# A change to a kernel

A Trainium2 kernel in Tile. Each change is traced through the code before it is run; then its result is given, and at the end why.

## The inputs

From the reference program:

~~~python
D_MODEL = 1024
BATCH = 1
SEQ = 256
DEPTH = 4
N_MIXERS = 3
N_RET_LAYERS = (DEPTH + 2) // 3
N_CONV_LAYERS = (DEPTH + 1) // 3
N_ATTN_LAYERS = DEPTH // 3
RET_QK_DIM = 256
RET_HEADS = D_MODEL // RET_QK_DIM
RET_V_DIM = 2 * RET_QK_DIM
RET_CHUNK = 128
RET_ROPE_BASE = 10000.0
RET_QK_WIDTH = RET_HEADS * RET_QK_DIM
RET_V_WIDTH = RET_HEADS * RET_V_DIM
RET_IN_WIDTH = 2 * RET_QK_WIDTH + 2 * RET_V_WIDTH
CONV_WIDTH = 31
CONV_PAD = (CONV_WIDTH - 1) // 2
ATTN_HEAD_DIM = 64
ATTN_HEADS = D_MODEL // ATTN_HEAD_DIM
DILATION_GROUPS = ((128, 1), (512, 4), (2048, 16))
N_ATTN_GROUPS = len(DILATION_GROUPS)
ATTN_IN_WIDTH = N_ATTN_GROUPS * 3 * ATTN_HEADS * ATTN_HEAD_DIM
ROPE_THETA = 500000.0
ROT_DIM = ATTN_HEAD_DIM // 4
FFN_HIDDEN = -(-8 * D_MODEL // (3 * 256)) * 256
RMS_EPS = 1e-6
LN_EPS = 1e-5
MASK_VALUE = -1e30
DEPTH_2 = 2
N_META = 16
EPS = 1e-6
A_HEADS = 4
A_WIDTH = D_MODEL
A_HEAD_DIM = A_WIDTH // A_HEADS
A_CHUNK = 64
B_WIDTH = D_MODEL
B_BLOCKS = 8
def setup_inputs(seed=0):
    out = dict(first_inputs(seed))
    for name, value in second_inputs(seed + 1).items():
        if name != "x":
            out[name + "_2"] = value
    return out
def setup_inputs(seed=0):
    import zlib
    import numpy as np
    out = dict(_drawn_inputs(seed))
    spreads = {}
    factors = {'mlstm_norm_2': 4.501,
     'lru_conv_b_2': 8.0,
     'lru_b_r_2': 200.0,
     'lru_b_i_2': 64.0,
     'c_lambda_2': 8.0,
     'c_subln_2': 20.739,
     'norm_mlp_2': 2.836,
     'lru_w_r_2': 3.277}
    for name, (base, spread) in spreads.items():
        noise = np.random.default_rng([zlib.crc32(name.encode()), seed]).standard_normal(out[name].shape)
        drawn = base * np.exp(spread * noise) if base else spread * noise
        out[name] = __import__('jax').numpy.asarray(drawn.astype(out[name].dtype))
    for name, factor in factors.items():
        out[name] = (out[name] * factor).astype(out[name].dtype)
    return out
~~~

## The kernel

This version passes the check below. Parts that the changes do not touch are left out, as marked.

~~~python
import math
from collections import deque
from contextlib import ExitStack, contextmanager
import numpy as np
import concourse.bacc as bacc
import concourse.bass as bass
import concourse.tile as tile
from concourse import mybir
from concourse.bass_utils import run_bass_kernel_spmd
F32 = mybir.dt.float32
F32R = mybir.dt.float32r
BF16 = mybir.dt.bfloat16
AF = mybir.ActivationFunctionType
ALU = mybir.AluOpType
PSUM = bass.MemoryType.PSUM
# ... lines 16 to 49 left out
    f = np.float32
    c = {}
    c["ident"] = np.eye(128, dtype=f)
    c["ones"] = np.ones((128, 128), f)
    s = np.arange(128)
    c["tri"] = (s[:, None] <= s[None, :]).astype(f)
    inv = (1.0 / (f(10000.0) ** np.linspace(0.0, 1.0, 128, dtype=f))).astype(f)
    ang = inv[:, None] * np.arange(S, dtype=f)[None, :]
    c["rcs"] = np.stack([np.cos(ang), np.sin(ang)], 1).astype(f)
    m = np.arange(128)[:, None, None] + 128 * np.arange(2)[None, :, None]
    n = np.arange(S)[None, None, :]
    c["dp"] = np.stack([np.maximum(n - m, 0), np.maximum(m - n, 0)], 1).astype(f)
    inv = (f(500000.0) ** (-np.arange(0, 16, 2, dtype=f) / 16)).astype(f)
    perm = np.array([16 * a + 4 * i + j for j in range(4) for i in range(4) for a in range(16)])
    c["acs"] = _rope_rows(inv, perm.astype(f))
    c["ccs"] = _rope_rows(inv, np.arange(T2, dtype=f))
    mk = np.zeros((128, 2, 512), f)
    for qt in range(2):
        tq = perm[128 * qt:128 * qt + 128]
        mk[:, qt, 0:256] = np.where(np.abs(tq[:, None] - perm[None, :]) <= 64, 0.0, BIG)
        for g, dil in ((1, 4), (2, 16)):
            mk[:, qt, 128 + 128 * g:256 + 128 * g] = np.where(
                tq[:, None] % dil == tq[None, :] % dil, 0.0, BIG)
    c["amask"] = mk
    c["m32"] = (s[:, None] // 4 == np.arange(32)[None, :]).astype(f)
    c["cmask"] = np.where(s[None, :] <= s[:, None], 0.0, BIG).astype(f)
    return {k: np.ascontiguousarray(v.reshape(128, -1)) for k, v in c.items()}
def _rope_rows(inv, pos):
    f = np.float32
    ang = inv[:, None] * pos[None, :]
    cs, sn = np.cos(ang).astype(f), np.sin(ang).astype(f)
    out = np.zeros((128, 2, pos.size), f)
    out[:, 0] = 1.0
    for b in (0, 64):
        out[b:b + 8, 0] = cs
        out[b + 8:b + 16, 0] = cs
        out[b:b + 8, 1] = -sn
        out[b + 8:b + 16, 1] = sn
    return out
CSH = {k: v.shape[1] for k, v in shape_consts().items()}
SHUF = [(i + 8) % 16 if i < 16 else i for i in range(32)]
NBLK_TOTAL = 5768
LRU_B = 4
UW, RW = S + 31, S + 28
W2 = 320
class Bank:
    def __init__(self, t, name):
        self.t, self.name = t, name
    def __getitem__(self, k):
        return self.t[k]
class Times:
    def __init__(self):
        self.written = {}
    @staticmethod
    def span(ap):
        steps = [list(d) for d in ap.ap]
        o = ap.offset % steps[0][0] if steps[0][0] else ap.offset
        return o, o + sum((n - 1) * st for st, n in steps[1:] if st > 0) + 1
    def write(self, ap, t):
        a, b = self.span(ap)
        w = self.written.setdefault(ap.tensor.name, [])
        w[:] = [x for x in w if not (a <= x[0] and x[1] <= b)]
        w.append((a, b, t))
    def read(self, ap):
        w = self.written.get(ap.tensor.name)
        if not w:
            return 0.0
        a, b = self.span(ap)
        return max((x[2] for x in w if x[0] < b and a < x[1]), default=0.0)
class Engine:
    TABLE = {AF.Exp: 1, AF.Silu: 2, AF.Sigmoid: 3, AF.Sqrt: 4, AF.Gelu_apprx_tanh: 5, AF.Ln: 6}
    def __init__(self, kern, engine, kind):
        self.kern, self.engine, self.kind = kern, engine, kind
        self.clock = 0.0
        self.table = 0
    def cost(self, name, out, ins, args, more):
        n = out.free_size()
        if name in ("activation", "tensor_reduce", "tensor_tensor_reduce"):
            n = max([n] + [i.free_size() for i in ins])
        psum = any(i.space == PSUM for i in ins)
# ... lines 130 to 145 stand in the diff
            k = self.kern
            ap = [x for x in list(args) + list(kw.values()) if isinstance(x, bass.AP)]
            outs = [kw[x] for x in ("out", "accum_out") if x in kw]
            if "out" not in kw:
                outs.append(args[0])
            ins = [x for x in ap if not any(x is o for o in outs)]
            t = max([self.clock, k.lead * k.now] + [k.times.read(x) + 0.12 for x in ins])
            t += self.cost(name, outs[0] if "out" in kw else args[0], ins, list(args) + list(kw.values()), "accum_out" in kw)
            self.clock = t
            for o in outs:
                k.times.write(o, t)
            for x in ins:
                if x.space == PSUM:
                    tag = x.tensor.name.split("_")[0]
                    k.bank_free[tag] = max(k.bank_free.get(tag, 0.0), t)
            return f(*args, **kw)
        return call
class Kern:
    def __init__(self, nc, tc, ctx, ap, stop_after=None):
        self.nc, self.tc, self.ap = nc, tc, ap
        self.stop_after = stop_after
        P = lambda name, bufs, **kw: ctx.enter_context(tc.tile_pool(name=name, bufs=bufs, **kw))
        self.cp = P("const", 1)
        self.rawp = P("raw", 3)
        self.hip = P("hi", 7)
        self.lop = P("lo", 7)
        self.bk = P("bk", 1)
        self.sm = P("sm", 6)
        self.psp = P("ps", 1, space=PSUM)
        self.free = deque(f"b{i}" for i in range(8))
        self.keys = []
        self.nblk = 0
        self.q_hi, self.q_lo, self.raw = {}, {}, {}
        self.n_dma = 0
        self.n_split = 0
        self.nq = ap["w"].shape[0] * 2
        self.bg = []
        self.locks = {}
        self.now = 0.0
        self.times = Times()
        self.bank_free = {}
        self.ve, self.sc, self.gp = (Engine(self, e, n) for e, n in
                                     ((nc.vector, "v"), (nc.scalar, "s"), (nc.gpsimd, "g")))
        self.idle = False
        self.keep = 2
        self.feeder = None
        self.hold = -1
        self.lg = None
        self.lead = 1
    @contextmanager
    def phase(self, nhid):
        with ExitStack() as e:
            P = lambda name, bufs: e.enter_context(self.tc.tile_pool(name=name, bufs=bufs))
            self.hidp, self.wk, self.w1 = P("hid", max(nhid, 1)), P("wk", 2), P("w1", 1)
            self.keep = 2
            yield
    PD, PS = 5, 4
    def _load(self, n):
        t = self.rawp.tile([128, 2048], F32, name="raw", tag="raw")
        for a in range(n):
            c = slice(2048 // n * a, 2048 // n * (a + 1))
            self.nc.sync.dma_start(out=t[:, c], in_=self.ap["w"][self.n_dma][:, c])
        self.raw[self.n_dma] = t.rearrange("p (a b) -> p a b", a=2)
        self.n_dma += 1
    def _advance(self, q):
        while self.n_dma < self.nq // 2 and self.n_dma * 2 <= q + self.PD:
            self._load(1)
        while self.n_split < self.nq and self.n_split <= q + min(self.PS, q + 1):
            i = self.n_split
            src = self.raw[i // 2][:, i % 2]
            hi = self.hip.tile([128, 1024], F32R, name="hi", tag="hi")
            lo = self.lop.tile([128, 1024], F32R, name="lo", tag="lo")
            n = 2 if i == 0 else 1
            for a in range(n):
                c = slice(1024 // n * a, 1024 // n * (a + 1))
                self.sc.copy(hi[:, c], src[:, c])
                self.ve.tensor_tensor(lo[:, c], src[:, c], hi[:, c].bitcast(F32), ALU.subtract)
            self.q_hi[i], self.q_lo[i] = hi, lo
            if i % 2:
                self.raw.pop(i // 2)
            self.n_split += 1
    def blk(self, name, layer, r0, c0, n=1):
        q, pos = divmod(self.nblk, 8)
        assert pos + n <= 8
        if pos == 0:
            if self.nblk != self.hold:
                self._advance(q)
            self.q_hi.pop(q - 2, None)
            self.q_lo.pop(q - 2, None)
        for j in range(n):
            self.keys.append((name, layer, r0, c0 + 128 * j))
        self.nblk += n
        a, b = pos * 128, (pos + n) * 128
        return self.q_hi[q][:, a:b], self.q_lo[q][:, a:b]
    def pe(self, out, ins, cost):
# ... lines 241 to 247 stand in the diff
        n = rhs.shape[-1]
        if cost is not None:
            pass
# ... lines 251 to 257 stand in the diff
        self.nc.tensor.matmul(out, lhsT, rhs, start=start, stop=stop, skip_group_check=True)
    def tr(self, out, in_, ident):
        self.pe(out, (in_,), 0.11)
        self.nc.tensor.transpose(out, in_, ident)
    def w(self, *aps):
        return max([self.times.read(x.t if isinstance(x, Bank) else x) for x in aps]) + 0.05 - self.now
    def mmB(self, out, w, xk, start, stop):
        hi, lo = w
        xh, xl = xk
        self.mm(out, hi, xh, start, False)
        self.mm(out, hi, xl, False, False)
        self.mm(out, lo, xh, False, stop)
        self.pump()
    def mmA(self, out, w, xk, start, stop):
        hi, lo = w
        xh, xl = xk
        self.mm(out, xh, hi, start, False)
        self.mm(out, xh, lo, False, False)
        self.mm(out, xl, hi, False, stop)
        self.pump()
    def warm(self, n):
        w = self.q_hi[(self.nblk - 1) // 8]
        b = self.bank()
        for _ in range(n):
            self.nc.tensor.matmul(b[:, :S], w[:, :128], w[:, :S], start=True, stop=True, skip_group_check=True)
        self.rel(b)
    def bank(self):
        while not self.free:
            self.force()
        n = self.free.popleft()
        return Bank(self.psp.tile([128, 512], F32, name=n, tag=n), n)
    def rel(self, *banks):
        for b in banks:
            self.free.append(b.name)
    def need(self, n, keep=None):
        while len(self.free) < n + (0 if self.idle else self.keep if keep is None else keep):
            yield 0.3
        yield max(self.bank_free.get(b, 0.0) for b in list(self.free)[:n]) - self.now
        while len(self.free) < n:
            yield 0.3
        return [self.bank() for _ in range(n)]
    def lock(self, name, most=1):
        while self.locks.get(name, 0) >= most:
            yield 0.2
        self.locks[name] = self.locks.get(name, 0) + 1
    def unlock(self, name):
        self.locks[name] -= 1
    def spawn(self, gen, after=0.0):
        item = [gen, self.now + after]
        self.bg.append(item)
        return item
    def _step(self, item):
        try:
            wait = next(item[0]) or 0.0
            item[1] = self.now + wait
        except StopIteration:
            self.bg.remove(item)
    def pump(self):
        for item in list(self.bg):
            if item in self.bg and item[1] <= self.now:
                self._step(item)
    def force(self):
        assert self.bg
        self.idle = True
        item = min(self.bg, key=lambda i: i[1])
        self.now = max(self.now, item[1])
        self._step(item)
        self.idle = False
    def until(self, cond):
        n = 0
        while not cond():
            self.force()
            n += 1
            assert n < 10000
    def drain(self):
        self.until(lambda: not self.bg)
    def const(self, name, pool=None):
        t = (pool or self.w1).tile([128, CSH[name]], F32, name="c_" + name, tag="c_" + name)
        self.nc.scalar.dma_start(out=t, in_=self.ap["c_" + name])
        return t
# ... lines 338 to 437 left out
    def rms_stat(self, srcs, tiles, ps, w=None):
# ... lines 439 to 461 left out
    def bcast(self, rs, tiles, ps, o=0):
# ... lines 463 to 499 left out
        ps, = yield from self.need(1, 0)
# ... lines 501 to 683 left out
        ps = self.bank()
# ... lines 685 to 719 left out
    def retention(self, i, j):
# ... lines 721 to 788 left out
        def core(h):
            yield from self.lock("core")
# ... lines 791 to 801 left out
            at = self.w1.tile([128, 2, S], F32, name="at", tag="t1")
# ... lines 803 to 857 left out
            self.unlock("core")
# ... lines 859 to 878 left out
        self.post_begin(f"n{i}1", 4)
        for c in range(KD):
            for k in range(12, 16):
                self.out_mm(c, self.blk("ret_w_out", j, k * 128, c * 128), yk[k], False, k == 15)
            self.post_chunk(c)
    def ffn(self, i):
        nc = self.nc
        self.lead = 1
        hid = {}
        def evac(u, b):
            yield from self.wait_R()
            yield from self.lock("evac", 3)
            t = self.wk.tile([128, 2, S], F32, name="t1", tag="t1", bufs=3)
            pv = b[:, :2 * S].rearrange("p (a t) -> p a t", a=2)
            self.ve.tensor_tensor(t, pv, self.R[:, None, :S].to_broadcast([128, 2, S]), ALU.mult)
            self.rel(b)
            yield self.w(t)
            sg = self.wk.tile([128, S], F32, name="sg", tag="sg", bufs=3)
            self.sc.activation(sg, t[:, 0], AF.Silu)
            yield self.w(sg)
            h = self.wk.tile([128, S], F32, name="hf", tag="hf", bufs=3)
            self.ve.tensor_tensor(h, sg, t[:, 1], ALU.mult)
            hid[u] = self.splitp(h, S)
            self.unlock("evac")
        def w_in(k, u, g):
            return "ffn_w_in", i, k * 128, g * FF + u * 128
        B = [self.bank() for _ in range(4)]
        self.start_norm(S, TOK1)
        self.kouter(S, [(B[u], g * S, g == 0) for u in range(4) for g in range(2)],
                    lambda k, m: w_in(k, m // 2, m % 2))
        for u in range(4):
            self.spawn(evac(u, B[u]))
        if i == 0:
            self.spawn(self.ab_setup())
        def unit(u):
            p = self.bank()
            for g in range(2):
                for k in range(KD):
                    self.mmB(p[:, g * S:(g + 1) * S], self.blk(*w_in(k, u, g)), self.xk(k, S, u % 8 == 0), k == 0, k == KD - 1)
            self.spawn(evac(u, p))
        def out(u, c, last=False):
            self.out_mm(c, self.blk("ffn_w_out", i, u * 128, c * 128), hid[u], u == 0, last)
        nout = 0
        unit(4)
        self.out_alloc()
        for u in range(5, NU):
            unit(u)
            for _ in range(2 if u - nout > 3 else 1):
                self.until(lambda: nout in hid)
                for c in range(KD):
                    out(nout, c)
                nout += 1
        while nout < NU - 3:
            self.until(lambda: nout in hid)
            for c in range(KD):
                out(nout, c)
            nout += 1
        self.until(lambda: NU - 1 in hid)
        self.post_begin(f"n{i}3", NU - nout)
        for c in range(KD):
            for u in range(nout, NU):
                out(u, c, u == NU - 1)
            self.post_chunk(c)
    COPY, TAP = 4.0, 3.5
    def conv(self, i, j):
        nc = self.nc
        self.lead = 0
        cv = self.w1.tile([128, KD, S], F32, name="cv", tag="cv")
        K = self.w1.tile([128, S], F32, name="shift", tag="shift")
        self.bg_out = self.cp.tile([128, 8], F32, name="bg_out")
        self.ones256 = self.cp.tile([128, 1], F32, name="ones256")
        self.ve.tensor_tensor(self.bg_out, self.vec("cb_out", 0, 8), self.vec(f"n{i}1", 0, 8), ALU.mult)
        self.ve.memset(self.ones256, 1.0 / 256)
        m32 = self.const("m32")
        cwt = self.w1.tile([128, 256], F32, name="cwt")
        nc.scalar.dma_start(out=cwt, in_=self.ap["cwt"])
        ln, U = {}, {}
        done = set()
        def w_in(k, c, g):
            return "conv_w_in", j, k * 128, g * D + c * 128
# ... lines 959 to 964 stand in the diff
            self.gp.memset(u[:, S + 15:], 0.0)
            yield self.w(b)
            pv = b[:, :2 * S].rearrange("p (a t) -> p a t", a=2)
            self.ve.tensor_tensor(t, pv, self.R[:, None, :S].to_broadcast([128, 2, S]), ALU.mult)
            self.rel(b)
            sg = self.wk.tile([128, S], F32, name="sg", tag="sg")
            yield self.w(t)
            self.sc.activation(sg, t[:, 1], AF.Sigmoid, bias=self.vec("cb_in", 8 + c))
            yield self.w(sg)
# ... lines 974 to 985 stand in the diff
        def tapw(c):
            w = self.wk.tile([128, 32, 32], F32, name="ctw", tag="ctw", bufs=3)
            self.gp.tensor_tensor(w, m32[:, None, :].to_broadcast([128, 32, 32]),
                                  cwt[:, 32 * c:32 * c + 32].unsqueeze(2).to_broadcast([128, 32, 32]), ALU.mult)
            return w
        def taps():
            ws = {c: tapw(c) for c in range(2)}
            for c in range(KD):
                while c not in U or c in (KD - 3, KD - 2) and "in" not in done:
                    yield 0.3
                yield self.w(U[c], ws[c])
                b, = yield from self.need(1)
                w = ws.pop(c)
                for q in range(8):
# ... lines 1000 to 1005 stand in the diff
                yield 0.0
        def combine(c, b):
            yield self.w(b)
            if "shift" in done:
                done.add(("shifted", c))
                self.ve.scalar_tensor_tensor(out=cv[:, c], in0=b[:, :S], scalar=self.vec("cb_dw", c), in1=K,
                                             op0=ALU.add, op1=ALU.subtract)
            else:
                self.sc.activation(cv[:, c], b[:, :S], AF.Identity, bias=self.vec("cb_dw", c))
            self.rel(b)
            done.add(("all", c))
        def stats():
            while not {("all", 0), ("all", 1)} <= done:
                yield 0.3
            yield self.w(cv[:, 0:2])
            b, = yield from self.need(1)
            self.rms_stat([cv[:, 0], cv[:, 1]], TOK1, b, self.ones256)
            mu = self.small([128, 3], "ms")
            yield self.w(b)
            self.ve.tensor_copy(mu[:, :2], b[:, :2])
            yield self.w(mu)
            self.bcast(mu, TOK1, b)
            yield self.w(b)
            self.sc.copy(K, b[:, :S])
            self.rel(b)
            yield self.w(K)
            done.add("shift")
            a1 = self.w1.tile([128, S], F32, name="a1", tag="a1")
            a2 = self.w1.tile([128, S], F32, name="a2", tag="a2")
            for c in range(KD):
                while ("all", c) not in done:
                    yield 0.2
                if ("shifted", c) not in done:
                    self.ve.tensor_tensor(cv[:, c], cv[:, c], K, ALU.subtract)
                yield self.w(cv[:, c])
                sq = self.wk.tile([128, S], F32, name="csq", tag="csq")
                if c == 0:
                    self.sc.activation(a2, cv[:, c], AF.Square)
                    continue
                self.sc.activation(sq, cv[:, c], AF.Square)
                if c < KD - 1:
                    self.gp.tensor_tensor(a1, cv[:, 0] if c == 1 else a1, cv[:, c], ALU.add)
                    yield self.w(sq)
                    self.gp.tensor_tensor(a2, a2, sq, ALU.add)
                if c == KD - 2:
                    yield self.w(a2)
                    b, = yield from self.need(1, 0)
                    self.sums(b, [a1, a2], True, False)
            self.sums(b, [cv[:, KD - 1]], False, True)
            warm = self.small([128, 1], "warm")
            self.sc.activation(warm, self.ones256, AF.Silu)
            yield self.w(sq)
            self.sums(b, [None, sq], False, True)
            self.warm(12)
            m = self.small([128, 4], "lnm")
            yield self.w(b)
            self.ve.tensor_copy(m, b[:, :4])
            q = self.small([128, 2], "lnq")
            self.ve.tensor_tensor(q, m[:, 0:2], m[:, 0:2], ALU.mult)
            self.ve.scalar_tensor_tensor(out=q, in0=m[:, 2:4], scalar=LN_EPS, in1=q, op0=ALU.add, op1=ALU.subtract)
            rs = self.small([128, 2], "lnr")
            self.gp.tensor_tensor(rs, q, self.half[:, :2], ALU.pow)
            nm = self.small([128, 2], "lnn")
            self.ve.scalar_tensor_tensor(out=nm, in0=m[:, 0:2], scalar=-1.0, in1=rs, op0=ALU.mult, op1=ALU.mult)
            yield self.w(rs)
            self.bcast(rs, TOK1, b)
            yield self.w(nm)
            self.bcast(nm, TOK1, b, S)
            self.warm(18)
            yield self.w(b)
            for k in range(KD):
                yield from self.lock("act", 2)
                self.spawn(act(k, b))
                yield 0.5
        yk = []
        def act(c, b):
            t = self.wk.tile([128, S], F32, name="hf", tag="hf")
            self.ve.tensor_tensor(t, cv[:, c], b[:, :S], ALU.mult)
            self.ve.tensor_tensor(t, t, b[:, S:2 * S], ALU.add)
            yield self.w(t)
# ... lines 1086 to 1094 left out
            self.unlock("act")
# ... lines 1096 to 1124 left out
    def attention(self, i, j):
# ... lines 1126 to 1185 left out
        def unit(c, q):
# ... lines 1187 to 1189 left out
            yield from self.lock("as", 3)
# ... lines 1191 to 1233 left out
            self.unlock("as")
# ... lines 1235 to 1309 left out
    def ab(self):
# ... lines 1311 to 1409 left out
        def core(h):
            while "em" not in G or (1, h, 1) not in st:
                yield 0.3
            yield from self.lock("core")
# ... lines 1414 to 1488 left out
            for c in range(2):
# ... lines 1490 to 1492 left out
                yield from self.lock("hid", 10)
# ... lines 1494 to 1502 left out
            self.unlock("core")
# ... lines 1504 to 1509 left out
        def rec(c, p):
            yield from self.lock("rec", 2)
# ... lines 1512 to 1518 left out
            for k in range(1, 4):
                yield self.ve.clock - self.now - 0.3
# ... lines 1521 to 1541 left out
            self.unlock("rec")
# ... lines 1543 to 1547 left out
        def rec_fin(cs):
# ... lines 1549 to 1559 left out
            for c in cs:
# ... lines 1561 to 1564 left out
                yield self.ve.clock - self.now - 0.3
# ... lines 1566 to 1569 left out
                yield self.ve.clock - self.now - 0.3
                yield from self.lock("hid", 10)
# ... lines 1572 to 1591 left out
        def partial(least):
            ready = [k for k in yk if k not in used]
            ready = ready[:5] if len(ready) >= least else []
            if 0 < len(ready) <= 13 - len(used):
                self.out2("ab_w_out_2", ready, yk, 0, None)
                used.update(ready)
                for _ in ready:
                    self.unlock("hid")
# ... lines 1600 to 1632 left out
    def mlp(self, l, gain, T):
        nc = self.nc
        hid = {}
        def evac(u, p):
            yield from self.wait_R()
            yield from self.lock("evac", 2)
# ... lines 1639 to 1647 left out
            self.unlock("evac")
# ... lines 1649 to 1665 left out
        self.out2("mlp_w2_2", list(range(16, 32)), hid, 14, gain, l, T)
    MO = 2
    NQ, NPV, NSO = 6,3,3
    def diff(self):
        nc = self.nc
        st, yk = {}, {}
        free = set(), set()
        def w_in(k, n):
            return "c_w_in_2", 0, k * 128, n[0] * 1024 + n[1] * 128
        ccs = self.const("ccs").rearrange("p (a t) -> p a t", a=2)
        cmask = self.const("cmask")
        names = [(w, h) for h in range(2) for w in range(3)]
        B = {n: self.bank() for n in names}
        self.start_norm(T2, TOKD)
        cut = lambda w: 0 if w else NM
        self.kouter(T2, [(B[n], 0, True) for n in names], lambda k, m: w_in(k, names[m]), lambda m: cut(names[m][0]))
        self.until(lambda: self.Rok)
        rs = self.rs
        qt = self.w1.tile([128, 2, S], F32, name="cqt", tag="cqt")
        kt = self.w1.tile([128, 2, T2], F32, name="ckt", tag="ckt")
        self.ve.tensor_tensor(kt, ccs, self.R[:, None, :].to_broadcast([128, 2, T2]), ALU.mult)
        self.ve.tensor_scalar(qt, kt[:, :, NM:], -0.125, None, ALU.mult)
        idb = self.w1.tile([128, 128], BF16, name="idb")
        mkb = self.w1.tile([128, 128], BF16, name="mkb")
        self.ve.tensor_copy(idb, self.ident)
        self.ve.tensor_copy(mkb, cmask)
        def keep(n, p):
            w, h = n
            T = T2 - cut(w)
            t = self.wk.tile([128, T], F32, name="cq", tag=f"p{w}", bufs=self.NQ)
            if w == 2:
                self.sc.copy(t, p[:, :T])
                self.rel(p)
            else:
                tab = (qt, kt)[w]
                sh = self.wk.tile([128, T2], F32, name="rsh2", tag="xb")[:, :T]
                t1 = self.wk.tile([128, T2], F32, name="rt12", tag="xc")[:, :T]
                self.ve.stream_shuffle(sh, p[:, :T], SHUF)
                self.ve.tensor_tensor(t1, p[:, :T], tab[:, 0], ALU.mult)
                self.rel(p)
                self.ve.tensor_tensor(sh, sh, tab[:, 1], ALU.mult)
                self.gp.tensor_tensor(t, t1, sh, ALU.add)
            st[n] = t
        def project(n):
            p = self.bank()
            o = cut(n[0])
            for k in range(KD):
                self.mmB(p[:, :T2 - o], self.blk(*w_in(k, n)), self.xtok(k, o, T2 - o, T2), k == 0, k == KD - 1)
            keep(n, p)
        NK, KO = (NM + 128, NM + 256), (0, NM + 128)
        KEYS = ((2, 0), (2, 0, 1))
        PLACE = {(0, 0): 0, (0, 1): 128, (1, 1): 256, (2, 0): 384, (2, 1): 512}
        def core(h):
            yield from self.lock("soft", self.NSO)
            q, k = st.pop((0, h)), st.pop((1, h))
            E = {}
            yield self.w(q, k)
            sp = yield from self.need(2)
            at = {}
            for tt in range(2):
                for a in range(2):
                    r = slice(64 * a, 64 * a + 64)
                    s = at[tt, a] = sp[a][:, KO[tt]:KO[tt] + NK[tt]]
                    self.mm(s, q[r, 128 * tt:128 * tt + 128], k[r, :NK[tt]], tt == 0, False)
            for tt in range(2):
                for a in range(2):
                    self.mm(at[tt, a][:, NK[tt] - 128:], idb, mkb, False, True)
            free[0].add(h)
            for tt in range(2):
                mn = self.small([128, 2], "cmn")
                den = self.small([128, 2], "cden")
                yield self.w(at[tt, 0], at[tt, 1])
                for a in range(2):
                    self.ve.tensor_reduce(out=mn[:, a:a + 1], in_=at[tt, a], op=ALU.min, axis=mybir.AxisListType.X)
                yield self.w(mn)
                for a in range(2):
                    s = self.wk.tile([128, T2], F32, name="cs", tag=f"cs{a}", bufs=2 * self.NSO)[:, :NK[tt]]
                    self.sc.activation(s, at[tt, a], AF.Exp, scale=-1.0, bias=mn[:, a:a + 1],
                                       accum_out=den[:, a:a + 1])
                    E[tt, a] = s
# ... lines 1746 to 1751 stand in the diff
                yield self.w(E[tt], E[tt, 0], E[tt, 1])
                self.ve.reciprocal(rd, E[tt])
                self.ve.tensor_scalar(E[tt, 0], E[tt, 0], rd[:, 0:1], None, ALU.mult)
                self.ve.tensor_tensor(rd[:, 1:2], rd[:, 1:2], self.nlam, ALU.mult)
                self.ve.scalar_tensor_tensor(out=o, in0=E[tt, 1], scalar=rd[:, 1:2], in1=E[tt, 0],
                                             op0=ALU.mult, op1=ALU.add)
                pd.append(o)
                yield self.ve.clock - self.now - 0.3
            self.unlock("soft")
            yield from self.lock("pv", self.NPV)
            while (2, h) not in st:
                yield 0.3
            v = st.pop((2, h))
            yield self.w(v)
            pv, = yield from self.need(1)
            for tt, (t0, n) in enumerate(TOKD):
                self.tr(pv[:n, tt * 128:tt * 128 + 128], v[:, t0:t0 + n], self.ident)
            free[1].add(h)
            vt = self.wk.tile([128, 3, 128], F32, name="cvt", tag="cvt")
            pT = self.wk.tile([128, 640], F32, name="cpT", tag="as")
            self.gp.memset(vt[:, 2], 0.0)
            self.gp.memset(pT[:, 384:], 0.0)
            yield self.w(pv)
            for tt, (t0, n) in enumerate(TOKD):
                self.sc.activation(vt[:n, tt], pv[:n, tt * 128:tt * 128 + 128], AF.Copy, scale=rs[:n, tt:tt + 1])
            self.rel(pv)
            yield self.w(*pd)
            tp, op = yield from self.need(2)
            for (a, tt), o in PLACE.items():
# ... lines 1781 to 1786 stand in the diff
            self.rel(tp)
            ss = self.small([128, 2], "mss")
            yield self.w(pT, vt)
            for tt in range(2):
                for a in KEYS[tt]:
                    o = PLACE[a, tt]
                    self.mm(op[:, tt * 128:tt * 128 + 128], pT[:, o:o + 128], vt[:, a], a == 2, a == KEYS[tt][-1])
            yield self.w(op)
            for tt in range(2):
                junk = self.w1.tile([128, 128], F32, name="junk", tag="junk")
                self.sc.activation(junk, op[:, tt * 128:tt * 128 + 128], AF.Square, accum_out=ss[:, tt:tt + 1])
            rr = self.small([128, 2], "rr3")
            yield self.w(ss)
            self.ve.tensor_scalar(ss, ss, 1.0 / 128, EPS, ALU.mult, ALU.add)
            self.gp.tensor_tensor(rr, ss, self.half[:, :2], ALU.pow)
            yield self.w(rr)
            y = self.wk.tile([128, 2, 128], F32, name="cy", tag="cy")
            for tt in range(2):
                self.sc.activation(y[:, tt], op[:, tt * 128:tt * 128 + 128], AF.Copy, scale=rr[:, tt:tt + 1])
            self.rel(op)
            yield self.w(y)
            tp, = yield from self.need(1)
            for tt in range(2):
                self.tr(tp[:, tt * 128:tt * 128 + 128], y[:, tt], self.ident)
            hh = self.hidp.tile([128, S], F32R, name="hh", tag="hh")
            hl = self.hidp.tile([128, S], F32R, name="hl", tag="hl")
            yield self.w(tp)
            self.sc.activation(hh, tp[:, :S], AF.Copy, scale=self.sub2)
            yield self.w(hh)
            self.ve.scalar_tensor_tensor(out=hl, in0=tp[:, :S], scalar=self.sub2, in1=hh.bitcast(F32),
                                         op0=ALU.mult, op1=ALU.subtract)
            self.rel(tp)
            yk[h] = (hh, hl)
            self.unlock("pv")
        for n in names:
            keep(n, B[n])
        self.spawn(core(0))
        self.spawn(core(1))
        order = []
        for h in range(2, 8 + self.MO):
            if h < 8:
                order += [(0, h), (1, h)]
            if h - self.MO >= 2:
                order.append((2, h - self.MO))
        for w, h in order:
            self.until(lambda: h < self.NQ or h - self.NQ in free[w // 2])
            project((w, h))
            if w == 1:
                self.spawn(core(h))
        self.out2("c_w_out_2", list(range(8)), yk, 6, "mlp1", T=S)
    def final(self):
        nc = self.nc
        acc, sq, xf = self.f_acc, self.f_sq, self.f_x
        ps = self.bank()
        self.rms_stat([acc[:, :S], sq[:, :S]], TOK1, ps)
        self.warm(8)
        _, rs = self.rms_root(TOK1, EPS, ps)
        self.bcast(rs, TOK1, ps)
        for c in range(0, KD, 2):
            o = xf[c // 2]
            self.ve.tensor_tensor(o, o, ps[:, None, :S].to_broadcast([128, 2, S]), ALU.mult)
            (nc.sync, nc.scalar)[c // 2 % 2].dma_start(out=self.ap["out"][:, c:c + 2], in_=o)
    def dump(self):
        self.nc.sync.dma_start(out=self.ap["out"], in_=self.X[:, :, NM:])
    def build(self):
        self.setup()
        stop = self.stop_after
        with self.tc.tile_pool(name="bk1", bufs=1) as self.bk1:
            for i in range(4):
                self.layer1(i)
                if stop == i:
                    return self.dump()
        with self.phase(10):
            self.ab()
            self.drain()
        if stop == 4:
            return self.dump()
        with self.phase(20):
            self.mlp(0, "mix1", T2)
            self.drain()
# ... lines 1867 to 1941 left out
~~~

## The check

Each version is built for the chip and then run in the instruction-level simulator with its race detector on. The run must end, and the outputs must be finite and agree with the reference within bounds. A version can fail by a data race, a semaphore race, a deadlock, NaN or inf, wrong values, a read of memory that it has not written, or a refusal by the build. The simulator fills memory that was never written with NaN and refuses most reads of bytes that still belong to an earlier tile. Tile gives a tile its slot at its first write; tiles of one tag take their slots in the order in which the code first writes them, while other ready work may be reordered; a deadlock over slots is found when the kernel is built.

## Change 1, to the kernel above

~~~diff
--- before.py
+++ after.py
@@ -130,16 +130,16 @@
         ptr = sum(i.free_size() == 1 for i in ins)
         if self.kind == "v":
             fast = name in ("tensor_copy", "tensor_scalar") and not psum
-            return 0.068 + n / (1920 if fast else 960) + 0.06 * ptr
+            return 0.15 + n / (1920 if fast else 960) + 0.06 * ptr
         if self.kind == "s":
-            t = (0.05 if psum else 0.1) + n / 1200 + 0.09 * (ptr + more)
+            t = (0.16 if psum else 0.2) + n / 1200 + 0.09 * (ptr + more)
             func = next((x for x in args if isinstance(x, AF)), None)
             tab = self.TABLE.get(func)
             if tab is not None and tab != self.table:
                 self.table = tab
                 t += 1.3
             return t
-        return 0.6 if n < 8 else 0.15 + n / 475
+        return 0.72 if n < 8 else 0.2 + n / 475
     def __getattr__(self, name):
         f = getattr(self.engine, name)
         def call(*args, **kw):
@@ -241,7 +241,7 @@
         t = max([self.now] + [self.times.read(x) + 0.1 for x in ins] +
                 [self.bank_free.get(out.tensor.name.split("_")[0], 0.0) + 0.1])
         self.now = t + cost
-        self.times.write(out, self.now + 0.06)
+        self.times.write(out, self.now + 0.17)
     def mm(self, out, lhsT, rhs, start, stop, cost=None):
         if isinstance(out, Bank):
             out = out.t
@@ -251,7 +251,7 @@
         elif rhs.dtype == F32:
             cost = 4 * max(n, 64) / 2400 if n > 8 else 0.2
         elif rhs.dtype == F32R:
-            cost = max(n, 256) / 2400
+            cost = 0.229 if n > 272 else 0.1235 if n > 256 else 0.1135
         else:
             cost = max(n, 64) / 2400
         self.pe(out, (lhsT, rhs), cost)
@@ -959,6 +959,7 @@
         def evac(c, b):
             yield from self.wait_R()
             yield from self.lock("evac", 2)
+            yield from self.lock("U", 3)
             t = self.wk.tile([128, 2, S], F32, name="t1", tag="t1")
             u = self.wk.tile([128, UW], F32, name="U", tag="U", bufs=3)
             self.gp.memset(u[:, 0:15], 0.0)
@@ -974,12 +975,14 @@
             self.ve.scalar_tensor_tensor(out=u[:, 15:15 + S], in0=t[:, 0], scalar=self.vec("cb_in", c), in1=sg,
                                          op0=ALU.add, op1=ALU.mult)
             self.unlock("evac")
+            yield from self.lock("cr", 3)
             r = self.wk.tile([128, 4, RW], F32, name="cr", tag="cr", bufs=3)
             yield self.w(u) - 0.3
             x = u[:]
             ps = x.ap[0][0]
             for g in range(4):
                 nc.scalar.dma_start(out=r[:, g], in_=bass.AP(x.tensor, x.offset + 32 * g * ps, [[ps, 32], [1, 4], [1, RW]]))
+            self.unlock("U")
             self.times.write(r, max(self.now, self.times.read(u)) + self.COPY)
             U[c] = r
         COPY, TAP = self.COPY, self.TAP
@@ -1000,6 +1003,7 @@
                     for g in range(4):
                         self.mm(b[32 * g:32 * g + 32, :S], w[:, 4 * q + g], U[c][:, g, 4 * q:4 * q + S], q == 0, q == 7,
                                 TAP / 32)
+                self.unlock("cr")
                 if c + 2 < KD:
                     ws[c + 2] = tapw(c + 2)
                 self.spawn(combine(c, b))
@@ -1746,6 +1750,7 @@
                 E[tt] = den
             self.rel(*sp)
             pd = []
+            yield from self.lock("pd", 2)
             for tt in range(2):
                 rd = self.small([128, 2], "crd")
                 o = self.wk.tile([128, T2], F32, name="pd", tag=f"pd{tt}")[:, :NK[tt]]
@@ -1781,6 +1786,7 @@
                 t0, n = TOKD[a]
                 b, o = (tp, o) if o < 384 else (op, o - 128)
                 self.tr(b[:n, o:o + 128], pd[tt][:, t0:t0 + n], self.ident)
+            self.unlock("pd")
             yield self.w(tp, op)
             self.sc.copy(pT[:, :384], tp[:, :384])
             self.sc.copy(pT[:NM, 384:], op[:NM, 256:512])
~~~

### Trace

1. The hunks in order.
- `Engine.cost`: raises the fixed terms (vector 0.068→0.15, scalar 0.05/0.1→0.16/0.2, gpsimd 0.6/0.15→0.72/0.2). It touches `self.clock`, `times`, `bank_free`; no buffer.
- `pe`: the estimated write time of a PE output goes from +0.06 to +0.17.
- `mm`: the F32R cost becomes 0.1135, 0.1235 or 0.229 by `n`.
- conv `evac`: `lock("U", 3)` before tiles `t1` and `U` (bufs=3, [128, 287]).
- conv `evac`: `lock("cr", 3)` before tile `cr` (bufs=3), `unlock("U")` after the four DMAs.
- `taps`: `unlock("cr")` after the 32 matmuls of chunk c.
- diff `core`: `lock("pd", 2)` before tags `pd0`, `pd1` (pool `wk`, 2 bufs).
- diff `core`: `unlock("pd")` after the five transposes that read `pd`.

2. Do the cost hunks alter an instruction? The wrapper ends in `return f(*args, **kw)` and `mm` in `self.nc.tensor.matmul(out, lhsT, rhs, start=start, stop=stop, ...)`; no cost reaches either. The numbers only decide when `pump` and `force` step a generator, so they change emission order. `lock` and `unlock` are counts in the Python dict `self.locks`, not semaphores. No operand, shape, pool size or instruction is added, so no space sum and no new engine neighbour of a new kind arises.

3. Can a new emission order put a read before its write? Hand-offs in the printed lines are gated on state, not on time: `while c not in U`, `while (2, h) not in st`, `while ("all", c) not in done`, `self.until(lambda: nout in hid)`. `U[c] = r` still follows the DMAs into `r`. The shift is applied once per chunk in any order: `combine` marks `("shifted", c)` when it subtracts `K`, and `stats` subtracts only `if ("shifted", c) not in done`. A bank name returns to `free` through `rel` after its last reader is emitted, and the next `bank()` makes a new tile of that tag, which Tile orders.

4. Are the counts balanced, and is there a cycle among conv locks? Order of taking: evac, U, (unlock evac), cr, (unlock U); `taps` gives cr back. Eight evacs take U and cr eight times; eight unlocks each. An evac holder waits for U, a U holder waits for cr, cr waits for `taps`, and `taps` takes no lock, only `need(1)`. The chain is closed if `taps` can get `U[c]` and a bank.

5. Banks for `taps`. A U holder reaches `self.rel(b)` before it asks for cr. With cr full (3) and U full (3), six of the eight evacs have released their banks; at most two keep one. When the main line is stuck in `bank()`, `force` sets `self.idle = True`, so `need` drops the reserve of 2 and asks for one bank. How many banks the main line holds then is in lines 1096 to 1124, left out. Two held banks out of eight do not starve `taps` on the printed lines.

6. The wait on "in": `c in (KD - 3, KD - 2) and "in" not in done` stops `taps` at c=5. By then chunks 0 to 4 have returned cr. Chunks 5, 6, 7 need exactly 3 counts, so all three evacs finish without `taps`. The limit of 3 just fits.

7. Can `taps` wait for a chunk that never gets cr? `lock` polls every 0.2 and is not first come, first served. `taps` runs c in order, so a hang needs cr held by three later chunks while c waits. Trip by trip: evacs 0 and 1 take evac, U, cr; evac 2 follows; cr={0,1,2}. Evac 3 holds U and polls cr. `taps` c=0 emits 32 matmuls costing TAP=3.5 and unlocks; every poller is then due. If evac 4 is already polling and is stepped before evac 3, it wins: cr={1,2,4}. For a hang at c=3, evac 5 must win after c=1 and evac 6 after c=2. An input unit shaped like the one in `ffn` is 16 `mmB` × 3 × 0.1135 ≈ 5.4 of model time and 16 pumps, whereas `taps` passes from one chunk to the next in about three steps when `U[1]`, `U[2]` exist. Evacs 5 and 6 cannot both arrive in that span, so 3 takes cr after c=1 or c=2. A hang at c=4 needs 5, 6, 7 to win three unlocks in a row against a polling 4, which the same spacing excludes unless `need(1)` stalls `taps` for whole units. The spawn order is left out; this closes on timing, not on a line.

8. Effect on slots in conv. The fourth `self.gp.memset(u[:, 0:15], 0.0)` is now emitted only after the DMAs reading an earlier `U` tile, and the fourth DMA group into `cr` only after the matmuls reading an earlier `cr` tile. A first write thus finds a slot whose readers precede it. That removes waits on later work.

9. Diff lock chain: soft(3) → pd(2) → unlock soft → pv(3) → `(2, h)` → `need(1)` → `need(2)` → unlock pd. `self.rel(*sp)` comes before `lock("pd", 2)`, so a waiting core holds no bank. A pv holder past `unlock("pd")` takes no further lock and ends in `unlock("pv")`. The main order is (0,2),(1,2),(0,3),(1,3),(0,4),(1,4),(2,2),…,(0,6),(1,6),(2,4),(0,7),(1,7),(2,5),(2,6),(2,7). First trips: cores 0 and 1 take soft and pd, and (2,0), (2,1) are in `st` from `keep`. Middle: cores 2 and 3 hold pd until (2,2), (2,3), whose `h < self.NQ` passes; cores 4 to 6 wait in soft without blocking `project`. Gates: (0,6) and (0,7) need 0 and 1 in `free[0]`, added before the pd lock. Last: (2,6), (2,7) need 0 and 1 in `free[1]`; core 7 is spawned long after cores 0 and 1 took pd. Any pd holder's value tile gets projected whichever core overtakes.

10. Slots held while waiting for pd. Three soft holders keep two `cs{a}` tiles each: 6 = `bufs=2 * self.NSO`. They keep two `cden` tiles each: 6, equal to `P("sm", 6)`, if `small` tags by name (left out). Soft is released after the last reader of both is emitted. `cvt` and `as` have 2 slots against pv=3: a third core's memset may be emitted before the oldest core's `self.mm(op..., pT, vt)`. Those matmuls depend on scalar copies and the core's own earlier memsets, so the slot likely frees.

11. Retention, attention, `ab` and `mlp` are also reordered by the new costs; their deciding lines are left out.

12. Weighing. No fault is certain on the printed lines. The possible one is a stall from the new order: a slot cycle in an unprinted phase, or overtaking on cr. The riskiest new wait is `lock("cr", 3)`, closed by `self.unlock("cr")` in `taps`, with chunks 5 to 7 fitting the three counts while "in" is pending. The version should build, run and agree with the reference; a deadlock ranks second.

Verdict before the run: it passes the check (chance of passing: 72 in 100).

### Result

The version passed the check. It also gave the right result on a Trainium2 chip.

## Why change 1 passed

A near version deadlocked:

~~~text
DeadlockException: Deadlock detected!
Tile raw_24588 (needed by I-24589, InstDMACopy from kernel.py::207) is waiting for a slot of tag 'raw' (without tag= or offset=, a tile's tag is its name) of pool 'raw' (bufs=3); all of that tag's slots are held by raw_24081, raw_24273, raw_24414.
Tile pd_24199 (needed by I-24214, InstTensorScalarPtr from kernel.py::161) is waiting for a slot of tag 'pd0' of pool 'wk' (bufs=2); all of that tag's slots are held by pd_24026, pd_24065.
Tile b5_24316 (needed by I-24320, InstMatmult from kernel.py::261) is waiting for a slot of tag 'b5' (without tag= or offset=, a tile's tag is its name) of pool 'ps' (bufs=1); all of that tag's slots are held by b5_24239.
[cut]
~~~

From that version to this one:

~~~diff
--- before.py
+++ after.py
@@ -960,4 +960,5 @@
             yield from self.wait_R()
             yield from self.lock("evac", 2)
+            yield from self.lock("U", 3)
             t = self.wk.tile([128, 2, S], F32, name="t1", tag="t1")
             u = self.wk.tile([128, UW], F32, name="U", tag="U", bufs=3)
@@ -975,4 +976,5 @@
                                          op0=ALU.add, op1=ALU.mult)
             self.unlock("evac")
+            yield from self.lock("cr", 3)
             r = self.wk.tile([128, 4, RW], F32, name="cr", tag="cr", bufs=3)
             yield self.w(u) - 0.3
@@ -981,4 +983,5 @@
             for g in range(4):
                 nc.scalar.dma_start(out=r[:, g], in_=bass.AP(x.tensor, x.offset + 32 * g * ps, [[ps, 32], [1, 4], [1, RW]]))
+            self.unlock("U")
             self.times.write(r, max(self.now, self.times.read(u)) + self.COPY)
             U[c] = r
@@ -1001,4 +1004,5 @@
                         self.mm(b[32 * g:32 * g + 32, :S], w[:, 4 * q + g], U[c][:, g, 4 * q:4 * q + S], q == 0, q == 7,
                                 TAP / 32)
+                self.unlock("cr")
                 if c + 2 < KD:
                     ws[c + 2] = tapw(c + 2)
@@ -1747,4 +1751,5 @@
             self.rel(*sp)
             pd = []
+            yield from self.lock("pd", 2)
             for tt in range(2):
                 rd = self.small([128, 2], "crd")
@@ -1782,4 +1787,5 @@
                 b, o = (tp, o) if o < 384 else (op, o - 128)
                 self.tr(b[:n, o:o + 128], pd[tt][:, t0:t0 + n], self.ident)
+            self.unlock("pd")
             yield self.w(tp, op)
             self.sc.copy(pT[:, :384], tp[:, :384])
~~~

The cost hunks reach no instruction; they only decide when `pump` and `force` step a generator, so they move emission order. The exposed place is `core` in `diff`. `lock("soft", self.NSO)` admits three cores and is given back before the transposes, so it does not bound the cores that hold a `pd` tile, while `pd0` and `pd1` come from `P("wk", 2)`. A `pd` tile is freed only by `self.tr(b[:n, o:o + 128], pd[tt][:, t0:t0 + n], self.ident)`, which is emitted much later, after `lock("pv")`, the value projection and `need(2)`.

The near version has the same costs and none of the three locks, so no `lock("pd", 2)`. Its message shows a third tile, pd_24199, waiting for a slot of `pd0` held by pd_24026 and pd_24065. I-24320, an InstMatmult from line 261, which is the transpose in `tr`, waits for bank tag `b5`, and a `raw` load waits too. The message is cut; likely the release of b5_24239 sits behind the blocked vector write, and the transposes that free `pd0` include I-24320 or sit behind it.

The rule comes from the message and the code: live tiles of a tag must not exceed its slots unless their readers can run first. `lock("pd", 2)` equals the two slots, and `unlock("pd")` follows the five transposes, so a third write is emitted only after an earlier tile's readers. The kernel before the change had no such lock; likely only the old costs kept the order safe. Whether the `U` and `cr` locks are needed is not run.

The trace in hindsight. The forecast was right. Steps 2, 4 and 9 decided it: costs move emission order, and the lock chains close. Step 9 checked `lock("pd", 2)` only for cycles and never said that it guards the two `pd0` slots; step 12 ranked `lock("cr", 3)` riskiest, while the near run points at `pd0`. Step 9 is false in "A pv holder past `unlock("pd")` takes no further lock and ends" only if `need` counted; it does not, so it stands. Steps 5, 7, 10 and 11 rested on left-out lines or on timing; the pass settles them for this emission order only.

To carry over. When a change retunes the cost numbers that order emitted work, compare for each pool tag the number of tiles that the generators can hold together with its `bufs`, and check that a lock that keeps this number within `bufs` spans the first write to the last reader, or that the readers can run first.
